# A change to a kernel

A Trainium2 kernel in Tile. Each change is traced through the code before it is run; then its result is given, and at the end why.

## The inputs

From the reference program:

~~~python
D_MODEL = 1024
BATCH = 1
SEQ = 256
DEPTH = 4
GRID_W = 64
CTX_LEN = 256
N_MIXERS = 3
D_FF = 4 * D_MODEL
RMS_EPS = 1e-6
ROPE_BASE = 10000.0
Q_BLOCK = 128
FOURIER_GROUPS = 4
DIFF_HEADS = D_MODEL // 128
DIFF_HEAD_DIM = D_MODEL // (2 * DIFF_HEADS)
DIFF_V_DIM = 2 * DIFF_HEAD_DIM
MLA_HEADS = 16
MLA_NOPE_DIM = 64
MLA_ROPE_DIM = 32
MLA_V_DIM = 64
MLA_Q_RANK = 256
MLA_KV_RANK = 128
MLA_DOWN = MLA_Q_RANK + MLA_KV_RANK + MLA_ROPE_DIM
N_FOURIER = (DEPTH + 2) // 3
N_DIFF = (DEPTH + 1) // 3
N_MLA = DEPTH // 3
DEPTH_2 = 2
N_META = 16
BLOCK = 128
EPS = 1e-6
D_INNER = 2 * D_MODEL
SSD_HEAD_DIM = 64
SSD_HEADS = D_INNER // SSD_HEAD_DIM
SSD_GROUPS = 8
SSD_HEADS_PER_GROUP = SSD_HEADS // SSD_GROUPS
SSD_STATE = 128
CONV_WIDTH = 4
CONV_DIM = D_INNER + 2 * SSD_GROUPS * SSD_STATE
ATTN_HEAD_DIM = 64
ATTN_Q_HEADS = D_MODEL // ATTN_HEAD_DIM
ATTN_KV_HEADS = ATTN_Q_HEADS // 4
ATTN_REP = ATTN_Q_HEADS // ATTN_KV_HEADS
D_ATTN = ATTN_Q_HEADS * ATTN_HEAD_DIM
def setup_inputs(seed=0):
    out = dict(first_inputs(seed))
    for name, value in second_inputs(seed + 1).items():
        if name != "x":
            out[name + "_2"] = value
    return out
def setup_inputs(seed=0):
    import zlib
    import numpy as np
    out = dict(_drawn_inputs(seed))
    spreads = {}
    factors = {'fourier_b': 4.533,
     'diff_lambda_q1': 8.0,
     'diff_subln_g': 4.603,
     'mla_q_norm_g': 8.0,
     'mla_kv_norm_g': 8.0,
     'norm1_g_2': 2.787,
     'b_gate_2': 8.0,
     'conv_b_2': 6.111,
     'd_skip_2': 30.722,
     'ssd_norm_g_2': 4.14,
     'q_norm_g_2': 8.0,
     'k_norm_g_2': 8.0,
     'sinks_2': 8.0}
    for name, (base, spread) in spreads.items():
        noise = np.random.default_rng([zlib.crc32(name.encode()), seed]).standard_normal(out[name].shape)
        drawn = base * np.exp(spread * noise) if base else spread * noise
        out[name] = jnp.asarray(drawn.astype(out[name].dtype))
    for name, factor in factors.items():
        out[name] = (out[name] * factor).astype(out[name].dtype)
    return out
~~~

## The kernel

This version passes the check below. Parts that the changes do not touch are left out, as marked.

~~~python
import math
from contextlib import ExitStack
from types import SimpleNamespace
import numpy as np
import concourse.bass as bass
import concourse.tile as tile
from concourse import mybir
F32 = mybir.dt.float32
F32R = mybir.dt.float32r
AF = mybir.ActivationFunctionType
ALU = mybir.AluOpType
AX = mybir.AxisListType
P = 128
D = 1024
KT = D // P
DEPTH = 4
NL = 256
NF = 512
GRID_W = 64
EPS = 1e-6
DEPTH2 = 2
NMETA = 16
L2 = NMETA + NL
DFF = 4096
MIXG = 4
SWAP16 = [(i + 16) % 32 for i in range(32)]
SWAP8 = [i ^ 8 for i in range(32)]
def _units(w, kt, cols):
    k, m = w.shape
    nk, nm = k // (kt * P), m // cols
    return np.ascontiguousarray(
        w.reshape(nk, kt, P, nm, cols).transpose(3, 0, 2, 1, 4)
    ).reshape(nm, nk, P, kt * cols)
def _vecT(v):
    return np.ascontiguousarray(v.reshape(-1, P).T)
def _rot_perm():
    f = np.arange(16)
    return np.concatenate([f, 32 + f, 16 + f, 48 + f])
def _constants():
# ... lines 40 to 86 left out
    c["rope_d"] = np.concatenate([np.tile(co, (2, 1)), np.tile(si, (2, 1))], axis=1)
    co, si = axial(32)
    c["rope_m"] = np.concatenate([np.tile(co, (4, 1)), np.tile(si, (4, 1))], axis=1)
# ... lines 90 to 94 left out
    c["rot"] = np.concatenate(
        [np.tile(co[pm], (2, 1)), np.tile(si[pm], (2, 1))], axis=1).astype(f32)
    NEG = f32(-1e30)
# ... lines 98 to 106 left out
def prep(inp):
    f = {k: np.asarray(v) for k, v in inp.items()}
    o = dict(_constants())
    o["xtok"] = np.concatenate([f["x"][0], f["ctx"][0]], axis=0).reshape(4, P, 2, 512).transpose(0, 2, 1, 3)
    o["cT"] = np.ascontiguousarray(
        np.stack([f["c"][0], f["c_ctx"]], axis=1).reshape(KT, P, 2).transpose(1, 0, 2)).reshape(P, 16)
# ... lines 113 to 159 left out
    for l in range(DEPTH2):
# ... lines 161 to 176 left out
        dtb = np.tile(f["dt_bias_2"][l], 4).reshape(P, 1)
        al = np.tile(f["a_log_2"][l], 4).reshape(P, 1)
        dsk = _vecT(np.repeat(f["d_skip_2"][l], 64))
        sg = _vecT(f["ssd_norm_g_2"][l])
        qg = np.tile(f["q_norm_g_2"][l][pm], 2).reshape(P, 1)
        kg = np.tile(f["k_norm_g_2"][l][pm], 2).reshape(P, 1)
# ... lines 183 to 195 left out
    mm = np.zeros((P, 16), np.float32)
# ... lines 197 to 201 left out
PACKS = {
# ... lines 203 to 207 left out
BOTH = [(0, 0, NL), (1, NL, NF)]
V2 = dict(cw=0, cb=128, dtb=160, al=161, dsk=162, sg=178, qg=194, kg=195, bg=196, sk=212)
class Body:
    def __init__(self, ctx, tc, I, out, upto=None, dump=None):
        self.ctx, self.tc, self.nc, self.I, self.out = ctx, tc, tc.nc, I, out
        self.upto, self.dump = upto, dump
        self.n = 0
    def nm(self, s):
        self.n += 1
        return f"{s}_{self.n}"
    def pool(self, name, bufs=1, psum=False, ctx=None):
        kw = dict(space=bass.MemoryType.PSUM) if psum else {}
        return (ctx or self.ctx).enter_context(self.tc.tile_pool(name=name, bufs=bufs, **kw))
    def consts(self, name, pool, eng, late=False):
        parts = PACKS[name]
        t = pool.tile([P, sum(n for _, n in parts)], F32, name=name)
        d = eng.dma_start(t, self.I[name])
        if late:
            self.tc.keep_in_program_order(d)
        res, c = {}, 0
        for k, n in parts:
            res[k] = t[:, c:c + n]
            c += n
        return res
    def mm(self, cols=512):
        return self.ps.tile([P, 512], F32, tag="mm", name=self.nm("mm"))
    def aux(self):
        return self.pa.tile([P, 512], F32, tag="aux", name=self.nm("aux"))
    def sm(self, cols, tag=None):
        t = self.sp.tile([P, 16], F32, tag="sm", name=self.nm("sm"))
        return t[:, :cols]
    def g(self, dt=F32):
        return self.gp.tile([P, self.gcols], dt, tag="g", name=self.nm("g"))
    def raw(self, ap, cols):
        r = self.wr.tile([P, 2048], F32, tag="raw", name=self.nm("raw"))
        self.nc.sync.dma_start(r[:, :cols], ap)
        return r
    def loadw(self, ap, kt, c, by="c"):
# ... lines 246 to 249 left out
        for i in range(2):
# ... lines 251 to 254 left out
            hi = self.wh.tile([P, 1024], F32R, tag="whi", name=self.nm("whi"))
            lo = self.wl.tile([P, 1024], F32R, tag="wlo", name=self.nm("wlo"))
# ... lines 257 to 262 left out
            def get(part, k, c0, c1):
                i = c0 // (c // 2)
                return halves[i][part][:, k, c0 - i * c // 2:c1 - i * c // 2]
        else:
            def get(part, k, c0, c1):
                i = k // (kt // 2)
                return halves[i][part][:, k - i * kt // 2, c0:c1]
        return get
    def mm3(self, ps, w, c0, c1, xs, first=True, last=True):
        mm = self.nc.tensor.matmul
        n = len(xs)
        for k in range(n):
            mm(ps, w(0, k, c0, c1), xs[k][0], start=first and k == 0, stop=False)
            mm(ps, w(0, k, c0, c1), xs[k][1], start=False, stop=False)
        for k in range(n):
            mm(ps, w(1, k, c0, c1), xs[k][0], start=False, stop=last and k == n - 1)
    def linear(self, aps, xs, n, evac, m0=0):
        for u, ap in enumerate(aps):
            w = self.loadw(ap, 8, 256)
            for j in range(2):
                ps = self.mm()
                self.mm3(ps[:, :n], w, j * P, j * P + P, xs)
                evac(m0 + 2 * u + j, ps)
                yield
    def linear_k(self, aps, xs, n, evac, m0=0):
        mm = self.nc.tensor.matmul
# ... lines 289 to 301 left out
        for i, ps in enumerate(pss):
            evac(m0 + i, ps)
        yield
    def pipe_begin(self, a, b, lag):
        self.pp = (a, b, lag, [])
    def pipe_feed(self, items, fill, rate):
        a, b, lag, q = self.pp
        due = 0.0
        for it in items:
            q.append((it, a(*it)))
            due += rate
            while due >= 1.0:
                next(fill, 0)
                due -= 1.0
            if len(q) > lag:
                it, r = q.pop(0)
                b(*it, r)
    def pipe_end(self, fill, rate):
        a, b, lag, q = self.pp
        while q:
            for _ in range(int(rate)):
                next(fill, 0)
            it, r = q.pop(0)
            b(*it, r)
    def pair(self, n):
        if 2 * n <= self.gcols:
            t = self.g(F32R)
            return t[:, :n], t[:, n:2 * n]
        return self.g(F32R)[:, :n], self.g(F32R)[:, :n]
    def split(self, src):
        nc = self.nc
        n = src.shape[-1]
        hi, lo = self.pair(n)
        nc.scalar.copy(hi, src)
        nc.vector.tensor_tensor(out=lo, in0=src, in1=hi.bitcast(F32), op=ALU.subtract)
        return hi, lo
    def rstd_of(self, ss, dst, scale):
# ... lines 339 to 341 left out
        v = self.tp.tile([P, 272], F32, tag="rv", name=self.nm("rv"), bufs=1)[:p, :n]
        t = self.tp.tile([P, 272], F32, tag="rt", name=self.nm("rt"), bufs=1)[:p, :n]
# ... lines 344 to 350 left out
    def norm_rstd(self, *sqs, scale=1.0 / D):
        nc = self.nc
        q = sqs[0].shape[-1] // 4
        ss = self.aux()
        for i, sq in enumerate(sqs):
            for g in range(4):
                nc.tensor.matmul(ss[32 * g:32 * g + 32, :q], self.ones[:, :32],
                                 sq[:, g * q:g * q + q], start=i == 0, stop=i == len(sqs) - 1)
        r = self.rp.tile([P, 272], F32, tag="r", name=self.nm("r"))
        self.rstd_of(ss[:, :q], r[:, :q], scale)
        return r
    def norm_bc(self, r, n):
        bc, q = self.aux(), n // 4
        for g in range(4):
            self.nc.tensor.matmul(bc[:, g * q:g * q + q], self.sel[:, g * P:g * P + P], r[:, :q],
                                  start=True, stop=True)
        return bc[:, :n]
    def rstd_bcast(self, sqs, n, scale):
        return self.norm_bc(self.norm_rstd(*sqs, scale=scale), n)
    def sumsq(self, xs, n):
        nc = self.nc
        acc = None
        for k, x in enumerate(xs):
            sq = self.tp.tile([P, 512], F32, tag="sq", name=self.nm("sq"), bufs=2)
# ... lines 375 to 377 left out
            else:
                a2 = self.tp.tile([P, 512], F32, tag="sqa", name=self.nm("sqa"), bufs=2)
# ... lines 380 to 382 left out
    def mod_land(self, uu, where):
# ... lines 384 to 388 left out
        if where in ("h", "l"):
            for i in range(2):
                pool, tag = (self.wh, "whi") if where == "h" else (self.wl, "wlo")
                t = pool.tile([P, 1024], F32R, tag=tag, name=self.nm(tag)).bitcast(F32)
                self.nc.sync.dma_start(t, ap[:, 1024 * i:1024 * i + 1024])
# ... lines 394 to 400 left out
    def mod_a(self, r):
        nc = self.nc
        ps = self.aux()
        for k in range(8):
            gq = k % 4
            nc.tensor.matmul(ps[32 * gq:32 * gq + 32, :256], self.silu_c[:, 32 * k:32 * k + 32],
                             r[k // 2][:, 256 * (k % 2):256 * (k % 2) + 256], start=k < 4, stop=k >= 4)
        sb = self.tp.tile([P, 512], F32, tag="sqa", name=self.nm("modsb"), bufs=2)
        nc.scalar.copy(sb[:, :256], ps[:, :256])
        return sb
# ... lines 411 to 424 left out
    def mod_units(self, units, dst, where="r"):
        prev = None
        for i, uu in enumerate(units):
            sb = self.mod_a(self.mod_land(uu, where[i % len(where)]))
            if prev:
                self.mod_b(*prev, dst)
            prev = (uu, sb)
            yield
        self.mod_b(*prev, dst)
# ... lines 434 to 449 left out
    def norm_scale(self, l, comp, gidx, mod):
        t = self.vp.tile([P, KT, 2], F32, tag="nsc", name=self.nm("nsc"), bufs=3)
        self.nc.vector.scalar_tensor_tensor(
            out=t, in0=mod[:, comp * 8:comp * 8 + 8, :], scalar=1.0,
            in1=self.gains[:, gidx * 8:gidx * 8 + 8].unsqueeze(2).to_broadcast([P, KT, 2]),
            op0=ALU.add, op1=ALU.mult)
        return t
    def modulate(self, streams, n, asc, mod, shc):
        nc = self.nc
        acc = self.sumsq([self.x[k][:, :n] for k in range(KT)], n)
        bc = self.rstd_bcast([acc], n, 1.0 / D)
        res = []
        for k in range(KT):
            hi, lo = self.pair(n)
            for s, c0, c1 in streams:
                self.mod_tile(k, s, c0, c1, bc[:, c0:c1], asc, mod[:, shc * 8 + k, s:s + 1], hi, lo)
            res.append((hi, lo))
        return res
    def resid(self, m, ps, streams, mod, gc):
        for s, c0, c1 in streams:
            self.nc.vector.scalar_tensor_tensor(
                out=self.x[m][:, c0:c1], in0=ps[:, c0:c1], scalar=mod[:, gc * 8 + m, s:s + 1],
                in1=self.x[m][:, c0:c1], op0=ALU.mult, op1=ALU.add)
    def norm_new(self, asc, mod, shc):
        nb = self.nb = SimpleNamespace(asc=asc, mod=mod, shc=shc, done=set(), bc={})
        nb.acc = self.tp.tile([P, 512], F32, tag="sqa", name=self.nm("sqa"), bufs=2)
        nb.hs = [self.pair(NF) for _ in range(KT)]
    def norm_add(self, m, c0, c1):
        nc, acc = self.nc, self.nb.acc
        if m == 0:
            nc.scalar.activation(acc[:, c0:c1], self.x[m][:, c0:c1], AF.Square)
            return
        sq = self.tp.tile([P, 512], F32, tag="sq", name=self.nm("sq"), bufs=2)
        nc.scalar.activation(sq[:, c0:c1], self.x[m][:, c0:c1], AF.Square)
        nc.vector.tensor_tensor(out=acc[:, c0:c1], in0=acc[:, c0:c1], in1=sq[:, c0:c1], op=ALU.add)
    def norm_mod(self, s, k):
        nb = self.nb
        if (s, k) in nb.done:
            return
        nb.done.add((s, k))
        _, c0, c1 = BOTH[s]
        self.mod_tile(k, s, c0, c1, nb.bc[s], nb.asc, nb.mod[:, nb.shc * 8 + k, s:s + 1], *nb.hs[k])
    def mod_tile(self, k, s, c0, c1, bc, asc, sh, hi, lo):
        nc = self.nc
        t = self.tp.tile([P, 512], F32, tag="t", name=self.nm("t"), bufs=2)
        nc.vector.scalar_tensor_tensor(
            out=t[:, c0:c1], in0=self.x[k][:, c0:c1], scalar=asc[:, k, s:s + 1],
            in1=bc, op0=ALU.mult, op1=ALU.mult)
        nc.scalar.activation(hi[:, c0:c1], t[:, c0:c1], AF.Identity, bias=sh)
        nc.vector.scalar_tensor_tensor(
            out=lo[:, c0:c1], in0=t[:, c0:c1], scalar=sh,
            in1=hi[:, c0:c1].bitcast(F32), op0=ALU.add, op1=ALU.subtract)
# ... lines 502 to 517 left out
        nb, mm = self.nb, self.nc.tensor.matmul
        ws = [self.loadw(ap, 8, 256) for ap in aps]
        pss = [self.mm() for _ in range(4)]
        def go(i, k, c0, c1):
            w, o = ws[i // 2], (i % 2) * P
            h, l = [t[:, c0:c1] for t in nb.hs[k]]
            mm(pss[i][:, c0:c1], w(0, k, o, o + P), h, start=k == 0, stop=False)
            mm(pss[i][:, c0:c1], w(0, k, o, o + P), l, start=False, stop=False)
            mm(pss[i][:, c0:c1], w(1, k, o, o + P), h, start=False, stop=k == 7)
# ... lines 527 to 546 left out
    def relu2(self, ps, n):
        nc = self.nc
        t = self.tp.tile([P, 512], F32, tag="t", name=self.nm("t"), bufs=2)
        nc.scalar.activation(t[:, :n], ps[:, :n], AF.Relu)
        s = self.tp.tile([P, 512], F32, tag="t2", name=self.nm("t2"), bufs=2)
        nc.scalar.activation(s[:, :n], t[:, :n], AF.Square)
        hi, lo = self.pair(n)
        nc.vector.tensor_copy(hi, s[:, :n])
        nc.vector.tensor_tensor(out=lo, in0=s[:, :n], in1=hi.bitcast(F32), op=ALU.subtract)
        return hi, lo
# ... lines 557 to 559 left out
            def ev(m, ps):
                hid[m] = self.relu2(ps, n)
# ... lines 562 to 577 left out
    def start(self, mod):
        nc, I = self.nc, self.I
        mm = nc.tensor.matmul
# ... lines 581 to 601 left out
        for s in range(2):
            ss = self.sm(4)
            for i in range(4):
                sq = self.tp.tile([P, 512], F32, tag="sq", name=self.nm("sq"), bufs=2)
# ... lines 606 to 655 left out
        sh16 = self.vp.tile([P, KT, 2], F32, tag="gb", name=self.nm("sh16"), bufs=2)
        nc.vector.tensor_scalar(out=sh16, in0=mod[:, 0:8, :], scalar1=16.0, scalar2=None, op0=ALU.mult)
        shh = self.vp.tile([P, KT, 2], F32R, tag="shh", name=self.nm("shh"), bufs=1)
        shl = self.vp.tile([P, KT, 2], F32R, tag="shl", name=self.nm("shl"), bufs=1)
# ... lines 660 to 674 left out
        for g in range(MIXG):
            for half in range(2):
# ... lines 677 to 686 left out
                q = self.tp.tile([P, 512], F32, tag="t2", name=self.nm("q"), bufs=2)
                nc.scalar.copy(q[:, :258], pq[1][:, :258])
                t = self.tp.tile([P, 512], F32, tag="t", name=self.nm("t"), bufs=2)
# ... lines 690 to 696 left out
        gb = self.vp.tile([P, KT, 2], F32, tag="gb", name=self.nm("gb"), bufs=2)
# ... lines 698 to 709 left out
        for m, ps in enumerate(pss):
# ... lines 711 to 714 left out
        def ev(m, ps, streams):
            evf(m, ps, streams)
            self.norm_add(m, *streams[0][1:])
# ... lines 718 to 724 left out
    def fourier_ev(self, mod, gb):
        nc = self.nc
        def ev(m, ps, streams):
            t = self.tp.tile([P, 512], F32, tag="t", name=self.nm("t"), bufs=2)
            for s, c0, cc in streams:
                nc.scalar.activation(t[:, c0:cc], ps[:, c0:cc], AF.Identity,
                                     bias=gb[:, m, s:s + 1], scale=mod[:, 16 + m, s:s + 1])
            c0, cc = streams[0][1], streams[-1][2]
            nc.vector.tensor_tensor(out=self.x[m][:, c0:cc], in0=self.x[m][:, c0:cc], in1=t[:, c0:cc], op=ALU.add)
        return ev
    def fourier(self, j, hs, streams, n, mod):
        nc = self.nc
        mm = nc.tensor.matmul
        gb = self.vp.tile([P, KT, 2], F32, tag="gb", name=self.nm("gb"), bufs=2)
# ... lines 739 to 796 left out
        def ev(m, ps):
            evf(m, ps, streams)
        yield from self.linear([self.I["fourier_w"][j, u] for u in range(4)], fs, n, ev)
    def rope_tile(self, ps, dst, cos, sin, r0, r1, n, mask):
        nc = self.nc
        sh = self.tp.tile([P, 512], F32, tag="t", name=self.nm("t"), bufs=2)
        t = self.tp.tile([P, 512], F32, tag="t2", name=self.nm("t2"), bufs=2)
        nc.vector.stream_shuffle(sh[r0:r1, :n], ps[r0:r1, :n], mask)
        nc.vector.tensor_tensor(out=t[r0:r1, :n], in0=ps[r0:r1, :n], in1=cos[r0:r1, :n], op=ALU.mult)
        nc.vector.tensor_tensor(out=sh[r0:r1, :n], in0=sh[r0:r1, :n], in1=sin[r0:r1, :n], op=ALU.mult)
        nc.vector.tensor_tensor(out=dst[r0:r1, :n], in0=t[r0:r1, :n], in1=sh[r0:r1, :n], op=ALU.add)
    def transpose_p(self, p, pts, qi):
        nc = self.nc
        ps = self.aux()
        for j in range(2 * len(pts)):
            nc.tensor.transpose(ps[:, j * P:j * P + P], p[:, j * P:j * P + P], self.ident)
        for i, pt in enumerate(pts):
            nc.scalar.copy(pt[:, :, qi * P:qi * P + P],
                           ps[:, 256 * i:256 * i + 256].rearrange("p (j q) -> p j q", q=P))
    def diff(self, mod, nxt):
        nc = self.nc
        I = self.I
# ... lines 819 to 822 left out
        pr = self.mixp.tile([P, 2, 64], F32, name="lampr")
        lv = lamv.rearrange("p (a b e) -> p a b e", a=2, b=2)
        nc.vector.tensor_tensor(out=pr, in0=lv[:, :, 0, :], in1=lv[:, :, 1, :], op=ALU.mult)
        l2 = self.mixp.tile([P, 2], F32, name="l2")
        nc.vector.tensor_reduce(out=l2, in_=pr, axis=AX.X, op=ALU.add)
        nc.scalar.activation(l2, l2, AF.Exp)
        nlam = self.mixp.tile([P, 1], F32, name="nlam")
        nc.vector.tensor_tensor(out=nlam, in0=l2[:, 1:2], in1=l2[:, 0:1], op=ALU.subtract)
        nc.vector.tensor_scalar(out=nlam, in0=nlam, scalar1=lam_init, scalar2=None, op0=ALU.subtract)
        sg = self.mixp.tile([P, 1], F32, name="sg")
# ... lines 833 to 835 left out
        def ev_rope(dst):
            def ev(m, ps):
                t = self.g()
                self.rope_tile(ps, t, cos, sin, 0, P, 256, SWAP16)
                nc.scalar.copy(t[:, 256:512], ps[:, 256:512])
                dst[m] = t
            return ev
        def kq(g):
            yield from self.linear([I["diff_w"][g]], hs, 512, ev_rope(ks), m0=2 * g)
            yield from self.linear([I["diff_w"][8 + g]], hs, 512, ev_rope(qs), m0=2 * g)
# ... lines 846 to 860 left out
        of, rr = {}, {}
# ... lines 862 to 904 left out
        def finish(g):
            ss = self.aux()
            for i in range(2):
                sq = self.tp.tile([P, 512], F32, tag="sq", name=self.nm("sq"), bufs=2)
# ... lines 909 to 912 left out
            r = self.rp.tile([P, 272], F32, tag="r", name=self.nm("r"))
            self.rstd_of(ss[:, :256], r[:, :256], 1.0 / P)
            for i in range(2):
# ... lines 916 to 919 left out
                t = self.tp.tile([P, 512], F32, tag="t", name=self.nm("t"), bufs=2)
# ... lines 921 to 923 left out
        def ev_kq0(m, ps):
            ev_rope(ks if m < 2 else qs)(m % 2, ps)
        def qkv(g):
            yield from kq(g)
            yield from val(g)
        def out(m, ps, streams=BOTH):
            if m == 0:
                nxt()
            self.resid(m, ps, streams, mod, 2)
            self.norm_add(m, streams[0][1], streams[-1][2])
# ... lines 934 to 956 left out
    def mla(self, streams, mod):
        nc = self.nc
        I = self.I
# ... lines 960 to 976 left out
        def nrm(ms, scale, n):
            bc = self.rstd_bcast([down[m][1][:, :n] for m in ms], n, scale)
            res = []
            for m in ms:
                t = self.tp.tile([P, 512], F32, tag="t", name=self.nm("t"), bufs=2)
                nc.vector.scalar_tensor_tensor(out=t[:, :n], in0=down[m][0][:, :n],
                                               scalar=self.mixv[:, 1 + m:2 + m], in1=bc[:, :n],
                                               op0=ALU.mult, op1=ALU.mult)
                res.append(self.split(t[:, :n]))
            return res
# ... lines 987 to 1014 left out
        def keys(hp):
            ps = self.mm()
            self.mm3(ps, wkv, hp * P, hp * P + P, kvn)
            for i in range(2):
                t = self.g()
                nc.scalar.copy(t[0:64, :512], ps[64 * i:64 * i + 64, :])
                nc.vector.tensor_copy(t[64:96, :512], down["kr"][64:96, :512])
                kn[2 * hp + i] = t
# ... lines 1023 to 1038 left out
            s = self.aux()
            nc.tensor.matmul(s, qn[h][:, qi * P:qi * P + P], kn[h][0:96, :512], start=True, stop=True)
            mx = self.sm(1)
            nc.vector.tensor_reduce(out=mx, in_=s, axis=AX.X, op=ALU.max)
            nm = self.sm(1)
            nc.vector.tensor_scalar(out=nm, in0=mx, scalar1=-scale, scalar2=None, op0=ALU.mult)
            p = self.g()
            ac = self.sm(1)
            nc.scalar.activation(p[:, :512], s, AF.Exp, bias=nm, scale=scale, accum_out=ac)
            r = self.sm(1)
            nc.vector.reciprocal(r, ac)
            nc.vector.tensor_scalar(out=p[:, :512], in0=p[:, :512], scalar1=r, scalar2=None, op0=ALU.mult)
            return p
        def values(h, qi, p):
            hp, i = h // 2, h % 2
            if qi == 0:
                pts[h] = [self.g()[:, :512].rearrange("p (j q) -> p j q", q=256) for _ in range(2)]
            self.transpose_p(p, pts[h], qi)
            if i == 1 and qi == 1:
                o = self.aux()
                for j in range(4):
                    for ii in range(2):
                        hf, e0 = (2 * hp + ii) // 8, ((2 * hp + ii) % 8) * 64
                        nc.tensor.matmul(o[64 * ii:64 * ii + 64, 0:256], vs[j, hf][:, e0:e0 + 64],
                                         pts[2 * hp + ii][j // 2][:, j % 2], start=j == 0, stop=j == 3)
                os_[hp] = self.split(o[:, :NL])
        def proj():
            for hp in range(1, 8):
                keys(hp)
                yield
                queries(hp)
                yield
        def out(m, ps):
            self.resid(m, ps, streams, mod, 2)
        keys(0)
        queries(0)
        pj = proj()
        wo = self.linear_k([I["mla_wo"][0], I["mla_wo"][1]], os_, NL, out)
        for hp in range(8):
            items = [(h, qi) for h in (2 * hp, 2 * hp + 1) for qi in range(2)]
            fill = pj if hp < 7 else wo
            if hp == 0:
                self.pipe_begin(scores, values, 2)
            self.pipe_feed(items, fill, 0.5 if hp < 7 else 1)
            yield
        self.pipe_end(wo, 1)
        self.drain(wo)
        yield from self.linear([I["mla_wo"][u] for u in (2, 3)], [os_[h] for h in range(8)], NL, out, m0=4)
    def run(self, gen, fill, rate, start=0, early=iter(())):
        due = 0.0
        for i, _ in enumerate(gen):
            if i >= 2:
                next(early, 0)
            if i < start:
                continue
            due += rate
            while due >= 1.0:
                next(fill, 0)
                due -= 1.0
    def chain(self, *gens):
        for g_ in gens:
            yield from g_
    def rows_silu(self):
        nc = self.nc
        nc.scalar.dma_start(self.silu_b, self.I["cB"][0:1].to_broadcast([P, 2 * D]))
        for i in range(4):
            v = self.silu_b[:, 512 * i:512 * i + 512]
            th = self.tp.tile([P, 512], F32, tag="t", name=self.nm("t"), bufs=2)
            nc.scalar.activation(th, v, AF.Tanh, scale=0.5)
            nc.vector.scalar_tensor_tensor(out=v, in0=th, scalar=1.0, in1=v, op0=ALU.add, op1=ALU.mult)
            nc.vector.tensor_scalar(out=v, in0=v, scalar1=0.5, scalar2=None, op0=ALU.mult)
    def drain(self, g):
        for _ in g:
            pass
    def dump_x(self, n):
        for k in range(KT):
            self.nc.sync.dma_start(self.dump[k][:, :n], self.x[k][:, :n])
    def setup(self):
        nc, I = self.nc, self.I
        self.cp = self.pool("cp")
        self.vp = self.pool("vp")
        self.sp = self.pool("sp", 16)
        self.wr = self.pool("wr", 3)
        self.wh = self.pool("wh", 5)
        self.wl = self.pool("wl", 5)
        self.tp = self.pool("tp", 2)
        self.rp = self.pool("rp", 3)
        self.ps = self.pool("ps", 4, psum=True)
        self.pa = self.pool("pa", 4, psum=True)
        k0 = self.consts("k0", self.cp, nc.sync)
        self.ident, self.gains, self.mixv = k0["ident"], k0["gains"], k0["mixv"]
        self.modb, self.cT, self.metaT = k0["mod_b"], k0["cT"], k0["metaT"]
        self.ones = self.cp.tile([P, 32], F32, name="ones")
        nc.vector.memset(self.ones, 1.0)
        self.eps = self.cp.tile([P, 1], F32, name="eps")
        nc.vector.memset(self.eps, EPS)
    def first(self):
        nc, I = self.nc, self.I
        with ExitStack() as ctx:
            self.x = [t[:, NMETA:] for t in self.xt]
            self.mixp = self.pool("mixp", ctx=ctx)
            self.gp = self.pool("gp", 38, ctx=ctx)
            self.gcols = 520
            mp = self.pool("modp", ctx=ctx)
            cT = self.cT
            self.silu_c = mp.tile([P, 256], F32, name="silu_c")
            nc.vector.memset(self.silu_c, 0.0)
            th = mp.tile([P, 16], F32, name="th_c")
            nc.scalar.activation(th, cT, AF.Tanh, scale=0.5)
            nc.vector.scalar_tensor_tensor(out=th, in0=th, scalar=1.0, in1=cT, op0=ALU.add, op1=ALU.mult)
            nc.vector.tensor_scalar(
                out=self.silu_c.rearrange("p (k c) -> p k c", c=32)[:, :, 0:2],
                in0=th.rearrange("p (k c) -> p k c", c=2), scalar1=0.5, scalar2=None, op0=ALU.mult)
            mods = [mp.tile([P, 48, 2], F32, name=f"mod{l}") for l in range(DEPTH)]
            for m_ in mods:
                nc.vector.memset(m_, 0.0)
            self.silu_b = mp.tile([P, 2 * D], F32, name="silu_b")
            self.junk = mp.tile([P, D], mybir.dt.bfloat16, name="junk")
            for l in range(DEPTH):
                n = NF if l < DEPTH - 1 else NL
                streams = BOTH if l < DEPTH - 1 else BOTH[:1]
                mod = mods[l]
                def nxt_mix(l=l):
                    self.norm_new(self.norm_scale(l + 1, 1, l + 1, mods[l + 1]), mods[l + 1], 0)
                if l == 0:
                    self.start(mod)
                    self.rows_silu()
                elif l == 1:
                    self.drain(self.diff(mod, lambda: self.norm_new(self.norm_scale(1, 4, 5, mods[1]), mods[1], 3)))
                elif l == 2:
                    self.drain(self.mla(BOTH[:1], mod))
                    n, streams = NL, BOTH[:1]
                else:
                    asc = self.norm_scale(l, 1, l, mod)
                    hs = self.modulate(streams, n, asc, mod, 0)
                    self.drain(self.fourier(l // 3, hs, streams, n, mod))
                if self.upto == (1, l, 0):
                    self.dump_x(n)
                    return False
                hs = None
                if l >= 2:
                    asc = self.norm_scale(l, 4, 4 + l, mod)
                    hs = self.modulate(streams, n, asc, mod, 3)
                if l == 0:
                    rows = self.mod_rows(1, (2,) * 6, mods[1])
                elif l == 1:
                    rows = self.chain(self.mod_rows(2, (2, 2, 1, 1, 1, 1), mods[2]),
                                      self.mod_rows(3, (1,) * 6, mods[3]))
                w2 = {(ch, i): I["mlp_w2"][l, ch, i] for ch in range(4) for i in range(4)}
                def ev(m, ps, st=None, mod=mod, streams=streams):
                    self.resid(m, ps, st or streams, mod, 5)
                    if st:
                        self.norm_add(m, st[0][1], st[-1][2])
                mlp = self.mlp_gen([I["mlp_w1"][l, u] for u in range(16)], w2, hs, n, ev, nxt_mix if l < 2 else None)
                self.run(mlp, rows, (0.5, 0.6, 0.3, 0)[l], 12,
                         self.mod_units([20, 21, 22, 23], mod) if l == 0 else iter(()))
                if l != 1:
                    self.drain(rows)
                if self.upto == (1, l, 1):
                    self.dump_x(n)
                    return False
            acc = self.sumsq([self.x[k][:, :NL] for k in range(KT)], NL)
            bc = self.rstd_bcast([acc], NL, 1.0 / D)
            for k in range(KT):
                nc.vector.scalar_tensor_tensor(out=self.x[k][:, :NL], in0=self.x[k][:, :NL],
                                               scalar=self.gains[:, 64 + k:65 + k], in1=bc[:, :NL],
                                               op0=ALU.mult, op1=ALU.mult)
        return True
    def norm2(self, gidx):
        nc = self.nc
        acc = self.sumsq(self.x, L2)
        bc = self.rstd_bcast([acc], L2, 1.0 / D)
        res = []
        for k in range(KT):
            t = self.tp.tile([P, 512], F32, tag="t", name=self.nm("t"), bufs=2)
            nc.vector.scalar_tensor_tensor(out=t[:, :L2], in0=self.x[k],
                                           scalar=self.gains[:, gidx * 8 + k:gidx * 8 + k + 1],
                                           in1=bc[:, :L2], op0=ALU.mult, op1=ALU.mult)
            res.append(self.split(t[:, :L2]))
        return res
    def dt_path(self, hs, l, v):
        nc, I = self.nc, self.I
        mm = nc.tensor.matmul
        S = {}
        n = L2
        w = self.loadw(I["w_dt"][l], 8, 128, by="k")
        ps = self.mm()
# ... lines 1226 to 1249 left out
        for j, (c0, cn) in enumerate(((0, 128), (128, 128), (256, 16))):
            nc.tensor.transpose(pt[0:cn, 64 * j:64 * j + 64], dd[0:64, c0:c0 + cn], self.ident[0:64, 0:64])
            a = self.sc.tile([P, 64], F32, tag=f"dT{j}", name=self.nm("dT"))
# ... lines 1253 to 1255 left out
        ps = self.aux()
# ... lines 1257 to 1261 left out
        cs = self.sc.tile([P, 96], F32, tag="cs", name=self.nm("cs"))
# ... lines 1263 to 1265 left out
        csc = self.sc.tile([16, 32], F32, tag="csc", name=self.nm("csc"))
        nc.vector.tensor_scalar(out=csc, in0=ps[0:16, 96:128], scalar1=-1.0, scalar2=None, op0=ALU.mult)
        self.dT, self.cs, self.csc = dT, cs, csc
    def conv(self, m, ps):
        nc = self.nc
        t = self.tp.tile([P, 512], F32, tag="t", name=self.nm("t"), bufs=2)
# ... lines 1272 to 1278 left out
        th = self.tp.tile([P, 512], F32, tag="t2", name=self.nm("t2"), bufs=2)
# ... lines 1280 to 1282 left out
    def w416(self):
        return self.sc.tile([P, 416], F32, tag="w416", name=self.nm("w416"), bufs=6)
    def ssd_group(self, g, xs, B, C, zs, us):
        nc = self.nc
        mm = nc.tensor.matmul
# ... lines 1288 to 1291 left out
        for j, (c0, cn) in enumerate(((0, 128), (128, 128), (256, 16))):
# ... lines 1293 to 1295 left out
            t = self.xd.tile([cn, 256], F32, tag=f"xdt{j}", name=self.nm("xdt"))
# ... lines 1297 to 1300 left out
        cb2 = self.sc.tile([16, 16], F32, tag="cb2", name=self.nm("cb2"), bufs=2)
# ... lines 1302 to 1308 left out
        def decays(pr):
            es = []
            for i in range(2):
# ... lines 1312 to 1319 left out
                e2 = self.sc.tile([16, 16], F32, tag="e2", name=self.nm("e2"), bufs=5)
# ... lines 1321 to 1360 left out
        if g % 4 == 0:
            self.ss = self.pa.tile([P, 512], F32, tag="aux", name=self.nm("ss"))
        for pr in range(2):
            m = 2 * g + pr
            tt(out=us[m], in0=us[m], in1=zs[pr], op=ALU.mult)
            sq = self.tp.tile([P, 512], F32, tag="sq", name=self.nm("sq"), bufs=2)
# ... lines 1367 to 1369 left out
        if g % 4 == 3:
            r = self.rp.tile([P, 272], F32, tag="r", name=self.nm("r"))
# ... lines 1372 to 1387 left out
    def qk_ev(self, v, dst):
        nc = self.nc
        mm = nc.tensor.matmul
        grp = []
        def ev(m, ps):
            if not grp:
                self.qss = self.pa.tile([P, 512], F32, tag="aux", name=self.nm("qss"))
# ... lines 1395 to 1397 left out
            sq = self.tp.tile([P, 512], F32, tag="sq", name=self.nm("sq"), bufs=2)
# ... lines 1399 to 1404 left out
            r = self.rp.tile([P, 272], F32, tag="r", name=self.nm("r"))
# ... lines 1406 to 1416 left out
    def attention(self, qt, kt, vT, os_, fill, rate):
        nc = self.nc
        mm = nc.tensor.matmul
# ... lines 1420 to 1422 left out
        for nm_, c0, cn in (("a", 16, 128), ("b", 144, 128), ("m", 0, 16)):
# ... lines 1424 to 1426 left out
            t = self.sc.tile([cn, 256], F32, tag="v" + nm_, name=self.nm("v"))
# ... lines 1428 to 1434 left out
        sm3 = self.sc.tile([16, 8, 2, 16], F32, tag="sm3", name=self.nm("sm3"))
# ... lines 1436 to 1461 left out
                mm(s1[:, 0:144], qt[t][r, 16:144], kk[r, 0:144], start=True, stop=True)
                mm(s2[:, 0:272], qt[t][r, 144:272], kk[r, 0:272], start=True, stop=True)
                sm_ = self.w416()
                for c0, cn, s in ((0, 144, s1), (144, 272, s2)):
                    nc.vector.tensor_tensor_reduce(
                        out=sm_[:, c0:c0 + cn], in0=s[:, 0:cn], in1=self.amask[:, c0:c0 + cn], scale=1.0,
                        scalar=-3.0e38, op0=ALU.add, op1=ALU.max,
                        accum_out=mx[:, 2 * i + (c0 > 0):2 * i + (c0 > 0) + 1])
                sms.append(sm_)
            skb = sk[:, 2 * t:2 * t + 2].unsqueeze(2).to_broadcast([P, 2, 2])
            m = self.sm(4)
            m3 = m.rearrange("p (a b) -> p a b", b=2)
            nc.vector.scalar_tensor_tensor(out=m3, in0=mx.rearrange("p (a b) -> p a b", b=2), scalar=scale,
                                           in1=skb, op0=ALU.mult, op1=ALU.max)
            se = self.sm(4)
            nc.vector.tensor_tensor(out=se.rearrange("p (a b) -> p a b", b=2), in0=skb, in1=m3, op=ALU.subtract)
            nm = self.sm(4)
            nc.vector.tensor_scalar(out=nm, in0=m, scalar1=-1.0, scalar2=None, op0=ALU.mult)
            ac = self.sm(4)
            for i in range(2):
                for b, (c0, cn) in enumerate(((0, 144), (144, 272))):
                    c = 2 * i + b
                    nc.scalar.activation(sms[i][:, c0:c0 + cn], sms[i][:, c0:c0 + cn], AF.Exp,
                                         bias=nm[:, c:c + 1], scale=scale, accum_out=ac[:, c:c + 1])
            nc.scalar.activation(se, se, AF.Exp)
            rc = self.sm(4)
            nc.vector.tensor_tensor(out=rc, in0=ac, in1=se, op=ALU.add)
            nc.vector.reciprocal(rc, rc)
            for i in range(2):
                for b, (c0, cn) in enumerate(((0, 144), (144, 272))):
                    c = 2 * i + b
                    nc.vector.tensor_scalar(out=sms[i][:, c0:c0 + cn], in0=sms[i][:, c0:c0 + cn],
                                            scalar1=rc[:, c:c + 1], scalar2=None, op0=ALU.mult)
            return sms
        def apply(t, sms):
            o = self.mm()
            pas, pms = [], []
            for i in range(2):
                p = sms[i]
                ta, tm = self.aux(), self.aux()
                nc.tensor.transpose(ta[:, 0:128], p[:, 16:144], self.ident)
                nc.tensor.transpose(ta[:, 128:256], p[:, 160:288], self.ident)
                nc.tensor.transpose(ta[:, 256:384], p[:, 288:416], self.ident)
                nc.tensor.transpose(tm[0:16, 0:16], sm3[:, t, i, :], self.ident[0:16, 0:16])
                nc.tensor.transpose(tm[0:16, 16:144], p[:, 0:16], self.ident)
                nc.tensor.transpose(tm[0:16, 144:272], p[:, 144:160], self.ident)
                pa = self.sc.tile([P, 384], F32, tag="pta", name=self.nm("pta"), bufs=2)
                nc.scalar.copy(pa, ta[:, 0:384])
                pmm = self.sc.tile([16, 272], F32, tag="ptm", name=self.nm("ptm"), bufs=2)
                nc.vector.tensor_copy(pmm, tm[0:16, 0:272])
                pas.append(pa)
                pms.append(pmm)
            for j in range(3):
                for i in range(2):
                    r = slice(64 * i, 64 * i + 64)
                    kv = 2 * (t // 4) + i
                    kc = slice(64 * kv, 64 * kv + 64)
                    if j == 0:
                        mm(o[r, 0:272], va["m"][:, kc], pms[i], start=True, stop=False)
                    elif j == 1:
                        mm(o[r, 16:272], va["a"][:, kc], pas[i][:, 0:256], start=False, stop=False)
                    else:
                        mm(o[r, 144:272], va["b"][:, kc], pas[i][:, 256:384], start=False, stop=True)
            os_[t] = self.split(o[:, :L2])
        self.pipe_begin(probs, apply, 1)
        self.pipe_feed([(t,) for t in range(8)], fill, rate)
        self.pipe_end(fill, int(rate))
        yield
    def second(self):
        nc, I = self.nc, self.I
        n = L2
        with ExitStack() as ctx:
            kp = self.pool("k2", ctx=ctx)
            k2 = self.consts("k2", kp, nc.sync)
            self.tri, self.stri, self.hsel, self.selh = k2["tri"], k2["stri"], k2["hsel"], k2["selh"]
            self.rot, self.amask, self.mmask = k2["rot"], k2["amask"], k2["mmask"][0:16]
            self.onesq = self.tri[:, 128:144]
            self.identb = kp.tile([P, P], mybir.dt.bfloat16, name="identb")
            nc.vector.tensor_copy(self.identb, self.ident)
            self.maskb = kp.tile([P, P], mybir.dt.bfloat16, name="maskb")
            nc.vector.tensor_scalar(out=self.maskb, in0=self.tri[:, 0:128], scalar1=-1.0, scalar2=1.0e30,
                                    op0=ALU.add, op1=ALU.mult)
            self.gp = self.pool("g2", 54, ctx=ctx)
            self.gcols = L2
            self.xd = self.pool("xd", 2, ctx=ctx)
            self.sc = self.pool("sc", 1, ctx=ctx)
            for l in range(DEPTH2):
                self.vec = self.sc.tile([P, 228], F32, tag="vec", name=self.nm("vec"))
                nc.sync.dma_start(self.vec, I["vec2"][l])
                def v(nm_, cnt):
                    return self.vec[:, V2[nm_]:V2[nm_] + cnt]
                self.sgh = self.sc.tile([P, 16], F32, tag="sgh", name=self.nm("sgh"))
                nc.vector.tensor_scalar(out=self.sgh, in0=v("sg", 16), scalar1=0.5, scalar2=None, op0=ALU.mult)
                bgh = self.sc.tile([P, 16], F32, tag="bgh", name=self.nm("bgh"))
                nc.vector.tensor_scalar(out=bgh, in0=v("bg", 16), scalar1=0.5, scalar2=None, op0=ALU.mult)
                hs = self.norm2(11 + l)
                W = I["w_in"][l]
                self.cwh = self.sc.tile([P, 160], F32, tag="cwh", name=self.nm("cwh"))
                nc.vector.tensor_scalar(out=self.cwh, in0=self.vec[:, 0:160], scalar1=0.5, scalar2=None, op0=ALU.mult)
                def ev_g3(m, ps):
                    g, j = m // 6, m % 6
                    if j < 2:
                        grp[g, j] = self.conv(2 * g + j, ps)
                    elif j < 4:
                        grp[g, j] = self.conv((16 if j == 2 else 24) + g, ps)
                    else:
                        th = self.tp.tile([P, 512], F32, tag="t2", name=self.nm("t2"), bufs=2)
                        nc.scalar.activation(th[:, :n], ps[:, :n], AF.Tanh, scale=0.5)
                        o = self.g()[:, :n]
                        nc.vector.scalar_tensor_tensor(out=o, in0=th[:, :n], scalar=1.0, in1=ps[:, :n],
                                                       op0=ALU.add, op1=ALU.mult)
                        grp[g, j] = o
                grp = {}
                self.ssr = {}
                yield from self.linear_k([W[0], W[1]], hs, n, ev_g3)
                self.dt_path(hs, l, v)
                lg = self.linear([W[u] for u in range(2, 24)], hs, n, ev_g3, m0=4)
                next(lg)
                next(lg)
                yield
                vT = {}
                def ev_v(m, ps):
                    t = self.g()[:, :n]
                    nc.scalar.copy(t, ps[:, :n])
                    vT[m] = t
                us, mg, gates, os_ = {}, {}, {}, {}
                def sd(kc, ys):
                    def ev(m, ps):
                        if kc == 0:
                            mg[m] = self.g()[:, :n]
                            nc.scalar.copy(mg[m], ps[:, :n])
                        else:
                            nc.vector.tensor_tensor(out=mg[m], in0=mg[m], in1=ps[:, :n], op=ALU.add)
                    return self.linear([I["w_sd"][l, u, kc] for u in range(4)], ys, n, ev)
                def ev_g(m, ps):
                    t = self.g()[:, :n]
                    nc.scalar.activation(t, ps[:, :n], AF.Tanh, bias=bgh[:, m:m + 1], scale=0.5)
                    if m < 8:
                        nc.vector.scalar_tensor_tensor(out=mg[m], in0=t, scalar=1.0, in1=mg[m],
                                                       op0=ALU.add, op1=ALU.mult)
                    else:
                        gates[m] = t
                fill = iter(())
                for g in range(8):
                    if g == 4:
                        fill = sd(0, self.ssd_norm(0, us))
                    sg_ = self.ssd_group(g, (grp[g, 0], grp[g, 1]), grp[g, 2], grp[g, 3], (grp[g, 4], grp[g, 5]), us)
                    for _ in range(4):
                        next(sg_, 0)
                        next(lg, 0)
                        next(fill, 0)
                        next(lg, 0)
                        next(fill, 0)
                    self.drain(sg_)
                    yield
                self.drain(fill)
                qk = {}
                yield from self.linear([W[u] for u in range(24, 29)], hs, n, self.qk_ev(v, qk))
                yield from self.linear([W[29]], hs, n, ev_v)
                sd1 = sd(1, self.ssd_norm(1, us))
                lgt = self.linear([W[u] for u in range(30, 38)], hs, n, ev_g)
                def chain(*gens):
                    for g_ in gens:
                        yield from g_
                fill = chain(sd1, lgt)
# ... lines 1627 to 1629 left out
                def ev_a(m, ps):
                    t = self.tp.tile([P, 512], F32, tag="t", name=self.nm("t"), bufs=2)
                    nc.vector.scalar_tensor_tensor(out=t[:, :n], in0=gates[8 + m], scalar=1.0, in1=ps[:, :n],
                                                   op0=ALU.add, op1=ALU.mult)
                    nc.vector.tensor_tensor(out=t[:, :n], in0=t[:, :n], in1=mg[m], op=ALU.add)
                    ms[m] = self.split(t[:, :n])
                yield from self.linear([I["w_ad"][l, u] for u in range(4)], [os_[t] for t in range(8)], n, ev_a)
                def ev_o(m, ps):
                    nc.vector.scalar_tensor_tensor(out=self.x[m], in0=ps[:, :n], scalar=0.5, in1=self.x[m],
                                                   op0=ALU.mult, op1=ALU.add)
# ... lines 1640 to 1644 left out
                def ev_m(m, ps):
                    nc.vector.tensor_tensor(out=self.x[m], in0=self.x[m], in1=ps[:, :n], op=ALU.add)
# ... lines 1647 to 1653 left out
    def build(self):
        nc, I = self.nc, self.I
        self.setup()
        xp = self.pool("xp")
        self.xt = [xp.tile([P, NMETA + NF], F32, name=f"x{k}") for k in range(KT)]
        for k in range(KT):
# ... lines 1660 to 1667 left out
def kernel(**inputs):
# ... lines 1669 to 1672 left out
    I = {k: nc.dram_tensor(f"in_{k}", list(a.shape), F32, kind="ExternalInput").ap() for k, a in arrays.items()}
    out = nc.dram_tensor("out_0", [KT, P, NL], F32, kind="ExternalOutput").ap()
    with tile.TileContext(nc) as tc:
        with ExitStack() as ctx:
            Body(ctx, tc, I, out).build()
    r = run_bass_kernel_spmd(nc, [{f"in_{k}": a for k, a in arrays.items()}], core_ids=[0])
    y = r.results[0]["out_0"].reshape(D, NL)
    return np.ascontiguousarray(y.T).reshape(1, NL, D)
~~~

## The check

Each version is built for the chip and then run in the instruction-level simulator with its race detector on. The run must end, and the outputs must be finite and agree with the reference within bounds. A version can fail by a data race, a semaphore race, a deadlock, NaN or inf, wrong values, a read of memory that it has not written, or a refusal by the build. The simulator fills memory that was never written with NaN and refuses most reads of bytes that still belong to an earlier tile. Tile gives a tile its slot at its first write; tiles of one tag take their slots in the order in which the code first writes them, while other ready work may be reordered; a deadlock over slots is found when the kernel is built.

## Change 1, to the kernel above

~~~diff
--- before.py
+++ after.py
@@ -1118,7 +1118,7 @@
         self.cp = self.pool("cp")
         self.vp = self.pool("vp")
         self.sp = self.pool("sp", 16)
-        self.wr = self.pool("wr", 3)
+        self.wr = self.pool("wr", 4)
         self.wh = self.pool("wh", 5)
         self.wl = self.pool("wl", 5)
         self.tp = self.pool("tp", 2)
@@ -1137,7 +1137,7 @@
         with ExitStack() as ctx:
             self.x = [t[:, NMETA:] for t in self.xt]
             self.mixp = self.pool("mixp", ctx=ctx)
-            self.gp = self.pool("gp", 38, ctx=ctx)
+            self.gp = self.pool("gp", 36, ctx=ctx)
             self.gcols = 520
             mp = self.pool("modp", ctx=ctx)
             cT = self.cT
@@ -1541,7 +1541,7 @@
             self.maskb = kp.tile([P, P], mybir.dt.bfloat16, name="maskb")
             nc.vector.tensor_scalar(out=self.maskb, in0=self.tri[:, 0:128], scalar1=-1.0, scalar2=1.0e30,
                                     op0=ALU.add, op1=ALU.mult)
-            self.gp = self.pool("g2", 54, ctx=ctx)
+            self.gp = self.pool("g2", 47, ctx=ctx)
             self.gcols = L2
             self.xd = self.pool("xd", 2, ctx=ctx)
             self.sc = self.pool("sc", 1, ctx=ctx)
~~~

### Trace

1. Hunks.
   - `self.wr = self.pool("wr", 4)` adds one `raw` slot of [128, 2048] fp32, 8192 bytes per partition, in both phases.
   - `self.pool("gp", 36, ...)` removes two slots of tag `g` in `first`, each 520 * 4 = 2080 bytes.
   - `self.pool("g2", 47, ...)` removes seven slots of tag `g` in `second`, each 272 * 4 = 1088 bytes.
   - No instruction, shape, index, bank or hand-written wait changes.

2. Space in `first`: +8192 - 4160 = +4032 bytes. Space in `second`: +8192 - 7616 = +576 bytes. The Trainium skill's SBUF page gives about 208 KiB usable, 212992 bytes. Printed pools in `first`:
   - `wr` 32768, `wh` and `wl` 40960, `tp` 18560, `rp` 3264
   - `sp` 1024, `xp` 16896, `gp` 74880, `modp` 12864

   The sum is 201216. `PACKS` and part of `mixp` are left out, so the total cannot be formed; about 11 KiB remains for `cp`, `vp` and `mixp`. No overflow is shown.

3. `raw` with four slots: `r = self.wr.tile(... tag="raw")`, then `dma_start(r[:, :cols], ap)`. A fifth load reuses a slot after the readers of the tile in it. More slots only relax waits, so this closes on the tile-by-tile allocation in `raw`.

4. `gp` at 36. `norm_new` takes `self.pair(NF)` eight times; 2 * 512 > 520, so that is 16 slots. In the MLP, hs holds 16 and one chunk of `relu2` pairs (8 pairs, if a chunk is 1024 wide) holds 16, which gives 32 <= 36. The bodies of `mlp_gen` and of the diff attention are left out, so the diff peak stays open.

5. `g2` at 47: which tiles stay live across the ssd loop? `norm2` returns eight `self.split(t[:, :L2])`. In `pair`, 2 * 272 = 544 > `gcols` = 272, so each pair takes two slots and hs takes 16. hs is read later by `self.linear([W[u] for u in range(24, 29)], hs, ...)` and by `lgt`, so no slot of it is freed in the loop.

6. Production of `grp` runs as follows.
   - `linear_k` makes m = 0..3 and two `next(lg)` make 4 and 5.
   - Each group calls `next(lg, 0)` eight times but consumes six tiles.
   - After g = 0 there are 14 made, after g = 1 there are 22, and after g = 3 there are 38.
   - So g = 4 starts with group 4's six tiles, group 5's six (30..35), and 36 and 37.

   The z tiles are `self.g()` in `ev_g3`. The storage of `conv` is left out; its result has the same role.

7. At g = 4, `fill = sd(0, self.ssd_norm(0, us))`. `linear` reads `xs[k][0]` and `xs[k][1]` for eight inputs: 16 slots if `ssd_norm` splits into `g`, whose body is left out. `sd` with kc == 0 takes `mg[m] = self.g()` for each m, and mg lives until the output stage. Every m reads all eight inputs, so ys is not released before the matmuls of m = 7.

8. Trips within g = 4, each `lg, fill, lg, fill`:
   - trip 0 makes 38, mg0, 39, mg1
   - trip 2 makes 42, mg4, 43, mg5
   - trip 3 makes 44, mg6, 45, mg7

   Could the matmuls of m = 7 run ahead of the mg writes? `ps` has four `mm` slots, first written in order. mm tiles of lg 44, fill 6, lg 45 and fill 7 can occupy all four, so the evacuation of fill 5 into mg5 must come first.

9. Live at mg5: hs 16, ys 16, mg 6, tiles 30..43 making 14. That is 52 with group 4's own tiles all released, and 53 with us[8]. The old pool has 54 slots; the new one has 47. Could group 5 release tiles early? Its `us` results are later in code order, and z is consumed in `tt(out=us[m], in0=us[m], in1=zs[pr], ...)`, so most of 30..43 cannot go. At most some B or C reads could move forward; those lines are left out.

10. The later peak is at `sd(1, self.ssd_norm(1, us))`: hs 16, mg 8, q and k tiles about 10, vT 2 and ys 16 make 52. Here attention can free vT and several q tiles without new `g` slots, because `probs` writes `w416`. So this peak may shrink to about 47 and is less decisive than step 9.

11. Data safety: a slot's reuse waits for its readers under Tile, and no byte is read under a new name. No race, NaN or wrong value follows from pool counts.

12. Weighing: the `g` demand during g = 4 looks like 52 or 53 slots against 47. The next `g` write would wait for ys, and ys waits for matmuls whose PSUM slots wait for that write. A slot cycle found at build is the likely first failure. Doubt remains over the storage of `conv` and `ssd_norm`; an overflow in `first` ranks second.

Verdict before the run: it deadlocks (chance of passing: 27 in 100).

### Result

The version deadlocked.

~~~text
DeadlockException: Deadlock detected!
Tile vec_4761_24970 (needed by I-24971, InstDMACopy from kernel.py::1550) is waiting for a slot of tag 'vec' of pool 'sc' (bufs=1); all of that tag's slots are held by vec_3203_16921.
Tile g_3677_19252 (needed by I-19253, InstTensorCopy from kernel.py::1592) is waiting for a slot of tag 'g' of pool 'g2' (bufs=47); all of that tag's slots are held by g_3227_16979, g_3228_16980, g_3230_16985, g_3231_16986, g_3233_16991, g_3234_16992, g_3236_16997, g_3237_16998, g_3239_17003, g_3240_17004, g_3242_17009, g_3243_17010, g_3245_17015, g_3246_17016, g_3248_17021, g_3249_17022, g_3503_18368, g_3507_18402, g_3535_18551, g_3538_18580, g_3562_18677, g_3566_18711, g_3581_18785, g_3585_18819, g_3596_18871, g_3599_18900, g_3614_18971, g_3618_19005, g_3621_19012, g_3622_19013, g_3623_19017 [cut]
Tile mm_3702_19389 (needed by I-19390, InstMatmult from kernel.py::275) is waiting for a slot of tag 'mm' of pool 'ps' (bufs=4); all of that tag's slots are held by mm_3676_19227, mm_3689_19294, mm_3697_19333, mm_3699_19360.
Tile whi_3734_19591 (needed by I-19593, InstTensorCopy from kernel.py::259) is waiting for a slot of tag 'whi' of pool 'wh' (bufs=5); all of that tag's slots are held by whi_3695_19329, whi_3707_19429, whi_3709_19433, whi_3716_19473, whi_3718_19477.
Tile raw_3865_20225 (needed by I-20226, InstDMACopy from kernel.py::243) is waiting for a slot of tag 'raw' of pool 'wr' (bufs=4); all of that tag's slots are held by raw_3733_19589, raw_3742_19633, raw_3771_19786, raw_3853_20154.
If the tiles on a line above must be live at the same time, raise bufs= for their tag or give some of them another tag.
  line 1675, in kernel: with tile.TileContext(nc) as tc:
~~~

## Trying a fix

Step 9 found the set and step 12 the cycle. The message shows it already at mg0: g_3677 is the copy from mm_3676. hs 16 and twelve group tiles precede likely ys; the list is cut. The repair tried here shrinks the live set before ys is released.

~~~diff
--- before.py
+++ after.py
@@ -1602,22 +1602,20 @@
                     else:
                         gates[m] = t
-                fill = iter(())
                 for g in range(8):
                     if g == 4:
-                        fill = sd(0, self.ssd_norm(0, us))
+                        self.drain(sd(0, self.ssd_norm(0, us)))
                     sg_ = self.ssd_group(g, (grp[g, 0], grp[g, 1]), grp[g, 2], grp[g, 3], (grp[g, 4], grp[g, 5]), us)
-                    for _ in range(4):
+                    for i in range(4):
                         next(sg_, 0)
                         next(lg, 0)
-                        next(fill, 0)
-                        next(lg, 0)
-                        next(fill, 0)
+                        if i < 2:
+                            next(lg, 0)
                     self.drain(sg_)
                     yield
-                self.drain(fill)
+                sd1 = sd(1, self.ssd_norm(1, us))
+                self.drain(sd1)
                 qk = {}
                 yield from self.linear([W[u] for u in range(24, 29)], hs, n, self.qk_ev(v, qk))
                 yield from self.linear([W[29]], hs, n, ev_v)
-                sd1 = sd(1, self.ssd_norm(1, us))
                 lgt = self.linear([W[u] for u in range(30, 38)], hs, n, ev_g)
                 def chain(*gens):
~~~

Six projections per group leave six group tiles at g = 4, so hs 16, ys 16 and mg 8 make 46 of 47. Draining sd1 before the q, k and v tiles removes the likely peak of 52. The remaining 42 steps of lg equal seven groups of six. Pool space stays as in change 1, and an overflow is still possible. Temporaries in the left-out ssd_norm, qk_ev or ssd_group could also take g slots, but passing is more likely than not. Chance of passing: 76 in 100.

The patched version passed the check.

The run confirms that `g2` at 47 and `wr` at 4 suffice once fewer tiles are live; the patched version was not run on a chip. "already at mg0" is false. Were g_3677 `mg[0]`, the PSUM tile of `mg[1]` would follow within a few names and would be held, but the next one held is mm_3689. The names fit `mg[1]`: mm_3689 is output 40, mm_3697 is `mg[2]`, mm_3699 is output 41, and the waiting mm_3702 is `mg[3]`. It cures the fault, giving up projection lookahead and the overlap of `sd` with `ssd_group` and attention. The sd1 move, a guess at left-out lines, was not tested alone.

## Why change 1 failed

The rule is that tiles of one tag are first written in code order and that a slot is reused only after the last use of the tile in it. Here the last readers of ys lie behind PSUM tiles whose evacuation needs that same slot, so no order that keeps the first writes of each tag in code order satisfies both pools. Before the change there were 54 slots, against the 52 or 53 tiles that step 9 counts.

On a chip. The build stops while the instructions are being ordered, so no program exists and nothing reaches a chip.

The trace in hindsight. Steps 7 to 9 decided it: hs and ys pinned, `mg` growing, four `mm` slots behind the blocked write. The trace put the crossing at mg5; by the spacing of the names the build already stops at `mg[1]`, by the same cycle. Step 9's 52 sets group 4's own tiles aside, but four of them, g_3503, g_3507, g_3535 and g_3538, are still held. With hs 16, ys 16, outputs 30 to 39 and `mg[0]` they make 47, so `mg[1]` is the 48th. Step 7 rested on the left-out `ssd_norm`, step 6 on the left-out `conv`. Step 8 rested on `conv` too, since a `conv` that first reads its PSUM tile into `t` can free it before its `g` write; at the stop the held outputs 40 and 41 are z outputs, which read PSUM in the `g` write itself. Step 4's doubt about `gp` is settled: the patched version keeps 36. It also keeps `wr` at 4, so the overflow that step 12 ranked second does not occur. Step 10's later peak was not run at 47 in its old order, since the patched version drains `sd1` before the q and k tiles are made.

To carry over. When a change lowers `bufs` of a tag whose tiles stay live across interleaved generators, count the live tiles at the write where a new consumer's inputs and outputs overlap. Then check whether the few PSUM slots stop the last reader from passing the blocked evacuation.
